# A change to a kernel

A Trainium2 kernel in raw Bass. Each change is traced through the code before it is run; then its result is given, and at the end why.

## The inputs

From the reference program:

~~~python
D_MODEL = 1024
BATCH = 1
SEQ = 1024
DEPTH = 1
MIX_WIDTH = D_MODEL
POOL_WIDTH = MIX_WIDTH // 2
SGU_WIDTH = MIX_WIDTH - POOL_WIDTH
POOL_WINDOWS = (2, 4, 8, 16)
POOL_GROUPS = len(POOL_WINDOWS)
POOL_GROUP_DIM = POOL_WIDTH // POOL_GROUPS
SGU_CHUNK = 128
SGU_HEADS = 4
SGU_HEAD_DIM = SGU_WIDTH // SGU_HEADS
IN_PROJ_WIDTH = POOL_WIDTH + 2 * SGU_WIDTH
PEER_HEADS = 8
PEER_N_KEYS = 128
PEER_N_EXPERTS = PEER_N_KEYS * PEER_N_KEYS
PEER_D_KEY = 256
PEER_HALF = PEER_D_KEY // 2
PEER_TOPK = 16
PEER_TOKEN_BLOCK = 128
N_MOD = 6
EPS = 1e-6
kernel_name = "hybrid_pool_sgu_peer_adaln"
_drawn_inputs = setup_inputs
def setup_inputs(seed: int = 0) -> dict:
    key = jax.random.key(seed)
    ks = jax.random.split(key, 20)
    f = jnp.float32
    D = D_MODEL
    L = DEPTH
    nrm = lambda k, shape, s: jax.random.normal(k, shape, f) * s
    return {
        "x": nrm(ks[0], (BATCH, SEQ, D), 1.0),
        "c": nrm(ks[1], (BATCH, D), 1.0),
        "w_ada": nrm(ks[2], (L, D, N_MOD * D), 0.5 * D ** -0.5),
        "b_ada": nrm(ks[3], (L, N_MOD * D), 0.02),
        "g_norm1": 1.0 + nrm(ks[4], (L, D), 0.05),
        "w_in": nrm(ks[5], (L, D, IN_PROJ_WIDTH), D ** -0.5),
        "w_pool": nrm(ks[6], (L, POOL_GROUPS, POOL_GROUP_DIM, POOL_GROUP_DIM), POOL_GROUP_DIM ** -0.5),
        "pool_scale": 1.0 + nrm(ks[7], (L, POOL_WIDTH), 0.1),
        "sgu_ln_g": 1.0 + nrm(ks[8], (L, SGU_WIDTH), 0.05),
        "sgu_ln_b": nrm(ks[9], (L, SGU_WIDTH), 0.02),
        "w_spatial": nrm(ks[10], (L, SGU_HEADS, SGU_CHUNK, SGU_CHUNK), SGU_CHUNK ** -0.5),
        "b_spatial": 1.0 + nrm(ks[11], (L, SGU_HEADS, SGU_CHUNK), 0.05),
        "w_out": nrm(ks[12], (L, MIX_WIDTH, D), MIX_WIDTH ** -0.5),
        "g_norm2": 1.0 + nrm(ks[13], (L, D), 0.05),
        "w_query": nrm(ks[14], (L, D, PEER_HEADS * PEER_D_KEY), D ** -0.5),
        "sub_keys": nrm(ks[15], (L, PEER_HEADS, 2, PEER_N_KEYS, PEER_HALF), PEER_HALF ** -0.5),
        "expert_down": nrm(ks[16], (L, PEER_N_EXPERTS, D), D ** -0.5),
        "expert_up": nrm(ks[17], (L, PEER_N_EXPERTS, D), PEER_HEADS ** -0.5),
        "g_final": 1.0 + nrm(ks[18], (D,), 0.05),
    }
def setup_inputs(seed=0):
    import zlib
    import numpy as np
    out = dict(_drawn_inputs(seed))
    spreads = {}
    factors = {'g_norm1': 2.98,
     'pool_scale': 2.839,
     'sgu_ln_g': 6.421,
     'sgu_ln_b': 27.971,
     'b_spatial': 4.462,
     'g_norm2': 14.271}
    for name, (base, spread) in spreads.items():
        noise = np.random.default_rng([zlib.crc32(name.encode()), seed]).standard_normal(out[name].shape)
        drawn = base * np.exp(spread * noise) if base else spread * noise
        out[name] = __import__('jax').numpy.asarray(drawn.astype(out[name].dtype))
    for name, factor in factors.items():
        out[name] = (out[name] * factor).astype(out[name].dtype)
    return out
~~~

## The kernel

This version passes the check below. Parts that the changes do not touch are left out, as marked.

~~~python
from contextlib import ExitStack
import numpy as np
import concourse.bass as bass
from concourse import mybir
F32 = mybir.dt.float32
U32 = mybir.dt.uint32
BF16 = mybir.dt.bfloat16
ALU = mybir.AluOpType
ACT = mybir.ActivationFunctionType
AX_X = mybir.AxisListType.X
P = 128
D = 1024
SEQ = 1024
TILES = SEQ // P
KC = D // P
HALF = 512
POOL_WINDOWS = (2, 4, 8, 16)
GROUPS = len(POOL_WINDOWS)
IN_WIDTH = 3 * HALF
N_MOD = 6
HEADS = 8
SIDES = 2 * HEADS
KEYS = 128
TOPK = 16
SLOTS = HEADS * TOPK
EPS = 1e-6
LOWEST = -3.0e38
PAIR = 2
PAIRS = HEADS // PAIR
RING = 8
TURN = PAIR * TOPK
ROWS_STEP = 15
ROUTE_STEPS = 18
COPY_SLOT = 2
# ... lines 35 to 40 stand in the diff
C_FIRST = P
C_BAND = C_FIRST + GROUPS * P
C_PREV = C_BAND + GROUPS * P
C_TRIL = C_PREV + GROUPS * P
C_IOTA = C_TRIL + P
C_EPS = C_IOTA + TOPK
C_ALL = C_EPS + 1
def shape_constants():
    out = np.zeros((P, C_ALL), np.float32)
    out[:, C_IDENT:C_IDENT + P] = np.eye(P)
    s, t = np.arange(P)[:, None], np.arange(P)[None, :]
    for g, w in enumerate(POOL_WINDOWS):
        near = (s <= t) & (s > t - w)
        eye = (s == t).astype(np.float32)
        out[:, C_FIRST + g * P:C_FIRST + (g + 1) * P] = near / np.minimum(t + 1.0, w) - eye
        out[:, C_BAND + g * P:C_BAND + (g + 1) * P] = near / float(w) - eye
        out[:, C_PREV + g * P:C_PREV + (g + 1) * P] = (s - P > t - w) / float(w)
    out[:, C_TRIL:C_TRIL + P] = s <= t
    out[:, C_IOTA:C_EPS] = np.arange(TOPK)
    out[:, C_EPS] = EPS
    return out
def build(nc, x, c, w_ada, b_ada, g_norm1, w_in, w_pool, pool_scale, sgu_ln_g, sgu_ln_b, w_spatial_t,
          b_spatial, w_out, g_norm2, w_query_t, sub_keys_t, experts, g_final, constants, x1_dram, out):
    with ExitStack() as ctx:
        def sb(name, shape, dt=F32):
            return ctx.enter_context(nc.sbuf_tensor(name, shape, dt))
        def sem(name):
            return ctx.enter_context(nc.semaphore(name))
# ... lines 69 to 76 stand in the diff
        squares = region_a[:, SPARE + D:SPARE + 2 * D]
        x1_fin = region_a[:, SPARE + 2 * D:SPARE + 3 * D]
        y = region_a[:, SPARE + 3 * D:SPARE + 4 * D]
        region_b = sb("region_b", [P, 16 * 1024])
        key_map = region_b[:, :].rearrange("p (k n) -> p k n", k=KC)
        ADA_W = KC * HALF
        ada_stage = [region_b[:, (2 + i) * ADA_W:(3 + i) * ADA_W].rearrange("p (k n) -> p k n", k=KC)
                     for i in range(2)]
        at = [0]
        def temp(n):
            at[0] += n
            assert at[0] <= 2 * ADA_W
            return region_b[:, at[0] - n:at[0]]
        x_in = temp(D)
        x_res = temp(D)
        h = temp(D)
        h_t = temp(D).rearrange("p (k t) -> p k t", k=KC)
        mixed_t = temp(D).rearrange("p (k t) -> p k t", k=KC)
# ... lines 95 to 100 left out
        mod = sb("mod", [P, N_MOD, D])
        mod_rows = mod[:, :, :].rearrange("p m d -> p (m d)")
        SHIFT1, SCALE1, GATE1, SHIFT2, SCALE2, GATE2 = range(N_MOD)
        gf = sb("gf", [P, D])
        const = sb("const", [P, C_ALL])
        ident = const[:, C_IDENT:C_IDENT + P]
        band_cur = const[:, C_FIRST:C_FIRST + GROUPS * P]
        band_gen = const[:, C_BAND:C_BAND + GROUPS * P]
        band_prev = const[:, C_PREV:C_PREV + GROUPS * P]
# ... lines 110 to 118 left out
        p_scale = sb("p_scale", [P, GROUPS])
        c_cols = sb("c_cols", [P, KC])
        c_act = sb("c_act", [P, KC])
        x1_next = sb("x1_next", [P, D])
        h2_next = sb("h2_next", [P, D])
        h2_t = sb("h2_t", [P, KC, P])
        ones = h2_t[:, 0, :]
        ada_sum = [h2_t[:, 1:5, :].rearrange("p k t -> p (k t)"),
                   mixed_t[:, 0:4, :].rearrange("p k t -> p (k t)")]
        g1, g2 = x1_next, h2_next
        diag = sb("diag", [P, RING, P])
# ... lines 130 to 149 left out
        stat = sb("stat", [P, 16])
# ... lines 151 to 154 left out
        banks = [ctx.enter_context(nc.psum_tensor(f"banks{i}", [P, D], F32)) for i in range(4)]
        ps_wide = banks[0]
        ps_v, ps_a = banks[1][:, 0:HALF], banks[1][:, HALF:D]
        ps_u, ps_pool = banks[2][:, 0:HALF], banks[2][:, HALF:D]
        ps_y, ps_sgu = banks[3][:, 0:HALF], banks[3][:, HALF:D]
        ps_ada = [banks[3][:, 0:HALF], banks[3][:, HALF:D]]
        ps_fold = [banks[1], banks[2]]
# ... lines 162 to 165 left out
        s_b_ada = sem("b_ada_loaded")
# ... lines 167 to 172 left out
        s_x_in = sem("x_in_loaded")
        s_x_res = sem("x_res_loaded")
        s_cact = sem("c_act_ready")
        s_ones = sem("ones_ready")
        s_acc = sem("ada_sum_steps")
        s_ada_ps = sem("ada_psum_ready")
        s_mod = sem("mod_rows_ready")
        s_scales = sem("scales_folded")
# ... lines 181 to 183 left out
        s_norm1 = sem("norm1_steps")
# ... lines 185 to 200 left out
        s_mixed = sem("mixed_ready")
        s_o = sem("out_psum_ready")
        s_x1 = sem("x1_steps")
        s_x1_st = sem("x1_stored")
        s_x1_free = sem("x1_free")
        s_wq = [sem(f"w_query{n}_loaded") for n in range(4)]
        s_keys = sem("keys_loaded")
        s_fold = sem("fold_psum_ready")
        s_fold_a = sem("key_map_by_act")
        s_fold_v = sem("key_map_by_vector")
        s_x1n = sem("x1_next_loaded")
        s_ssq2 = sem("ssq2_ready")
        s_norm2 = sem("norm2_steps")
# ... lines 214 to 217 left out
        s_score_sb = sem("score_ready")
        s_route = sem("route_steps")
        s_staged = sem("rows_staged")
        s_exp = sem("exp_ready")
        s_h2c = sem("h2_cur_ready")
        s_row = [sem(f"expert_row{r}_landed") for r in range(RING)]
        s_free = sem("ring_slots_free")
        s_dots = sem("dots_ready")
        s_gelu = sem("gelu_ready")
        s_weight = sem("weights_ready")
        s_diag = sem("diags_ready")
        s_zeroed = sem("sums_zeroed")
        s_sum = sem("sums_ready")
# ... lines 231 to 237 stand in the diff
        out_v = out.rearrange("b (t p) d -> (b t) p d", p=P)
        ada_v = w_ada.rearrange("l (p k) n -> (l p) k n", k=KC)
        w_in_v = w_in.rearrange("l (k p) n -> p (l k) n", p=P)
        w_out_v = w_out.rearrange("l (k p) n -> p (l k) n", p=P)
        block = ctx.enter_context(nc.Block())
        def spread(row, n):
            return row.rearrange("a n -> (a n)")[0:n].partition_broadcast(P)
        def apart(engine):
            engine.nop(nofuse=True)
        def mod_before(t):
            return 2 * N_MOD if isinstance(t, int) and t > TILES - 2 else EARLY + t
        @block.sync
        def _(sp):
            sp.sem_inc(s_x1_free, OPEN)
            sp.sem_inc(s_y_free, OPEN)
            sp.dma_start(c_cols[:, :], c.rearrange("b (p k) -> (b p) k", k=KC)).then_inc(s_const, 16)
# ... lines 254 to 263 stand in the diff
            sp.dma_start(mod[0:1, :, :].rearrange("p m d -> p (m d)"), b_ada.unsqueeze(0)).then_inc(s_b_ada, 16)
            sp.dma_start(g1[:, :], g_norm1.partition_broadcast(P)).then_inc(s_g1, 16)
            sp.dma_start(x_in, x_v[0]).then_inc(s_x_in, 16)
            load_ada(2)
            load_ada(3)
            for n, col in enumerate((2 * HALF, 0, HALF)):
                sp.dma_start(w_in_sb[:, :, col:col + HALF], w_in_v[:, :, col:col + HALF]).then_inc(s_w_in[n], 16)
# ... lines 271 to 276 stand in the diff
                         w_pool.rearrange("l g c d -> c (l g) d")).then_inc(s_small, 16)
# ... lines 278 to 295 stand in the diff
            with sp.Fori(2, TILES - 1) as t:
                mixer_loads(t)
                load_ada_late(t)
# ... lines 299 to 324 stand in the diff
                sp.wait_ge(s_out, 16 * (t + 1))
                sp.sem_inc(s_y_free, 1)
            sp.wait_ge(s_h2c, 1)
            with sp.Fori(0, TILES - 1) as t:
                expert_loads(t, False)
            expert_loads(TILES - 1, True)
        @block.gpsimd
        def _(pool):
            pool.sem_inc(s_turned, OPEN)
            nc.gpsimd.memset(a_prev, 0.0).then_inc(s_init, 1)
            def turn_pool_state(t):
                pool.wait_ge(s_pool, t + 1)
                apart(pool)
                nc.gpsimd.tensor_copy(a_prev, a_cur)
                nc.gpsimd.tensor_copy(band_cur, band_gen).then_inc(s_turned, 1)
            with pool.Fori(0, TILES - 1) as t:
                turn_pool_state(t)
            def gather_turn(t, q):
                turn = t * PAIRS + q
                for i in range(PAIR):
                    pool.wait_ge(s_route, OPEN + ROUTE_STEPS * turn + ROWS_STEP)
                    pool.wait_ge(s_free, turn * TURN + i * TOPK + 1)
                    apart(pool)
                    nc.gpsimd.tensor_copy(row_stage[i][:, :],
                                          expert_rows[:, bass.ds((q * PAIR + i) * TOPK, TOPK)]).then_inc(s_staged, 1)
                    pool.wait_ge(s_staged, turn * PAIR + i + 1)
                    for k in range(TOPK):
                        s = i * TOPK + k
                        pool.wait_ge(s_free, turn * TURN + s + 1)
                        apart(pool)
                        nc.gpsimd.indirect_dma_start(
                            ring[:, s % RING, :], None, experts,
                            bass.IndirectOffsetOnAxis(ap=row_stage[i][:, k:k + 1], axis=0),
                        ).then_inc(s_row[s % RING], 16)
            pool.wait_ge(s_fold, SIDES)
            with pool.Fori(0, TILES) as t:
                with pool.Fori(0, PAIRS) as q:
                    gather_turn(t, q)
        @block.tensor
# ... lines 364 to 383 stand in the diff
                pe.wait_ge(s_h, t + 1)
                for k in range(KC):
                    last = nc.tensor.transpose(ps_wide[:, k * P:(k + 1) * P], h[:, k * P:(k + 1) * P], ident)
                    if k % 4 == 3:
                        last.then_inc(s_tr, 1)
            def projection(t):
                pe.wait_ge(s_ht, 2 * (t + 1))
                if isinstance(t, int) and t == 0:
                    pe.wait_ge(s_w_in[0], 16)
                for k in range(KC):
                    last = nc.tensor.matmul(ps_v, h_t[:, k, :], w_in_sb[:, k, 2 * HALF:3 * HALF],
                                            start=(k == 0), stop=(k == KC - 1))
                last.then_inc(s_v, 1)
                if isinstance(t, int) and t == 0:
                    pe.wait_ge(s_w_in[1], 16)
                for k in range(KC):
                    last = nc.tensor.matmul(ps_a, h_t[:, k, :], w_in_sb[:, k, 0:HALF],
                                            start=(k == 0), stop=(k == KC - 1))
                last.then_inc(s_a, 1)
                if isinstance(t, int) and t == 0:
                    pe.wait_ge(s_w_in[2], 16)
                for g in range(GROUPS):
                    for k in range(KC):
                        last = nc.tensor.matmul(ps_u[:, g * P:(g + 1) * P],
                                                w_in_sb[:, k, HALF + g * P:HALF + (g + 1) * P], h_t[:, k, :],
                                                start=(k == 0), stop=(k == KC - 1))
                last.then_inc(s_u, 1)
            def mix(t):
                pe.wait_ge(s_a_sb, t + 1)
                pe.wait_ge(s_turned, OPEN + t)
                for g in range(GROUPS):
                    cols = slice(g * P, (g + 1) * P)
                    nc.tensor.matmul(ps_pool[:, cols], a_cur[:, cols], band_cur[:, cols], start=True, stop=False)
                    last = nc.tensor.matmul(ps_pool[:, cols], a_prev[:, cols], band_prev[:, cols],
                                            start=False, stop=True)
                last.then_inc(s_pool, 1)
                pe.wait_ge(s_ln, 6 * (t + 1))
                for g in range(GROUPS):
                    cols = slice(g * P, (g + 1) * P)
                    last = nc.tensor.matmul(ps_sgu[:, cols], vn[:, cols], w_sp_t[:, cols], start=True, stop=True)
                last.then_inc(s_sgu, 1)
                pe.wait_ge(s_pooled, t + 1)
                pe.wait_ge(s_mod, mod_before(t))
                for g in range(GROUPS):
# ... lines 428 to 439 stand in the diff
            spread_early(4)
            spread_early(5)
            pe.wait_ge(s_small, 96)
            pe.wait_ge(s_masked, 1)
            pe.wait_ge(s_init, 1)
            pe.wait_ge(s_w_out, 16)
            def mixer_iteration(t):
                pe.wait_ge(s_x1, OPEN + 2 * (t - 1))
                transposes(t)
                mix(t - 1)
                projection(t)
            with pe.Fori(1, TILES - 1) as t:
                mixer_iteration(t)
                spread_late(t)
            mixer_iteration(TILES - 1)
# ... lines 455 to 461 stand in the diff
                for k in range(KC):
                    last = nc.tensor.matmul(ps_fold[s % 2][:, k * KEYS:(k + 1) * KEYS],
                                            wq_t[:, s, k * P:(k + 1) * P], keys_t[:, s, :], start=True, stop=True)
                last.then_inc(s_fold, 1)
            def transposes2(t):
                pe.wait_ge(s_h2, t + 1)
                for k in range(KC):
                    last = nc.tensor.transpose(ps_h2[:, k * P:(k + 1) * P], h2_next[:, k * P:(k + 1) * P], ident)
                    if k % 4 == 3:
                        last.then_inc(s_tr2, 1)
            def scores(t, q):
                pe.wait_ge(s_h2t, 2 * (t + 1))
                pe.wait_ge(s_score_sb, OPEN + t * PAIRS + q)
                for k in range(KC):
                    last = nc.tensor.matmul(ps_score, h2_t[:, k, :], key_map[:, k, bass.ds(q * 4 * KEYS, 4 * KEYS)],
                                            start=(k == 0), stop=(k == KC - 1))
# ... lines 478 to 483 left out
            def add_expert(turn, s):
                pe.wait_ge(s_diag, turn * TURN + s + 1)
                for n in range(2):
                    last = nc.tensor.matmul(ps_sum[:, n * HALF:(n + 1) * HALF], diag[:, s % RING, :],
                                            ring[:, s % RING, D + n * HALF:D + (n + 1) * HALF],
                                            start=False, stop=False, skip_group_check=True)
                last.then_inc(s_free, 1)
            pe.wait_ge(s_fold_a, SIDES)
            pe.wait_ge(s_fold_v, SIDES)
# ... lines 493 to 497 left out
            def expert_tile(t, last):
                pe.wait_ge(s_fin, OPEN + 4 * t)
# ... lines 500 to 510 left out
            with pe.Fori(0, TILES - 1) as t:
                expert_tile(t, False)
            expert_tile(TILES - 1, True)
        @block.scalar
        def _(act):
            act.sem_inc(s_score_sb, OPEN)
            act.wait_ge(s_const, 32)
            nc.scalar.activation(c_act[:, :], c_cols[:, :], ACT.Silu).then_inc(s_cact, 1)
            def root(mean_sq, out_col, steps, base, scale):
                act.wait_ge(steps, base + 1)
                nc.scalar.activation(out_col, mean_sq, ACT.Sqrt, bias=eps, scale=scale).then_inc(steps, 1)
            def square1(t):
                act.wait_ge(s_x_in, 16 * (t + 1))
                act.wait_ge(s_tr, 2 * t)
                nc.scalar.activation(h, x_in, ACT.Square, accum_out=stat[:, 0:1]).then_inc(s_ssq1, 1)
                root(stat[:, 0:1], stat[:, 1:2], s_ssq1, 2 * t, 1.0 / D)
            def copy_h_t(t):
                for n in range(2):
                    act.wait_ge(s_tr, 2 * t + n + 1)
                    act.wait_ge(s_u, t)
                    nc.scalar.copy(h_t[:, 4 * n:4 * n + 4, :].rearrange("p k t -> p (k t)"),
                                   ps_wide[:, n * HALF:(n + 1) * HALF]).then_inc(s_ht, 1)
            def copy_pooled(t):
                act.wait_ge(s_pool, t + 1)
                act.wait_ge(s_y, OPEN + t)
                nc.scalar.copy(pooled_t, ps_pool).then_inc(s_pooled, 1)
            def copy_a_u(t):
                act.wait_ge(s_ln, 6 * t + 2)
                nc.scalar.activation(stat[:, 12:13], v_mean_var[:, 1:2], ACT.Sqrt, bias=eps).then_inc(s_v_root, 1)
                act.wait_ge(s_a, t + 1)
                act.wait_ge(s_turned, OPEN + t)
                nc.scalar.copy(a_cur, ps_a).then_inc(s_a_sb, 1)
                act.wait_ge(s_u, t + 1)
                act.wait_ge(s_mixed, 2 * t)
                nc.scalar.copy(u_t, ps_u).then_inc(s_u_sb, 1)
            square1(0)
            copy_h_t(0)
            square1(1)
            copy_a_u(0)
            with act.Fori(1, TILES - 1) as t:
                copy_h_t(t)
                copy_pooled(t - 1)
                square1(t + 1)
                copy_a_u(t)
            copy_h_t(TILES - 1)
# ... lines 556 to 561 stand in the diff
            act.wait_ge(s_mixed, 2 * TILES)
            for s in range(SIDES):
# ... lines 564 to 576 stand in the diff
                    nc.scalar.copy(h2_t[:, 4 * n:4 * n + 4, :].rearrange("p k t -> p (k t)"),
                                   ps_h2[:, n * HALF:(n + 1) * HALF]).then_inc(s_h2t, 1)
            def copy_score(t, q):
                turn = t * PAIRS + q
                act.wait_ge(s_score, turn + 1)
                act.wait_ge(s_route, OPEN + ROUTE_STEPS * turn)
                nc.scalar.copy(score[:, :, :].rearrange("p b k -> p (b k)"), ps_score).then_inc(s_score_sb, 1)
            def expert_weight(turn, q, s):
                act.wait_ge(s_dots, turn * TURN + s + 1)
                nc.scalar.activation(act_out[:, s:s + 1], act_in[:, s:s + 1], ACT.Gelu).then_inc(s_gelu, 1)
                act.wait_ge(s_gelu, turn * TURN + s + 1)
                nc.scalar.mul(weight[:, s:s + 1], gate[:, bass.ds(q * TURN + s, 1)],
                              act_out[:, s:s + 1]).then_inc(s_weight, 1)
# ... lines 590 to 592 left out
            def exp_logits(turn):
                act.wait_ge(s_route, OPEN + ROUTE_STEPS * turn + 10)
                nc.scalar.activation(expd, logits, ACT.Exp).then_inc(s_exp, 1)
            def expert_turn(t, q, t_next=None, q_next=None):
                turn = t * PAIRS + q
                act.wait_ge(s_route, OPEN + ROUTE_STEPS * (turn + 1))
                for s in range(TURN):
                    expert_weight(turn, q, s)
                    if t_next is not None and s == COPY_SLOT:
                        copy_score(t_next, q_next)
                    if t_next is not None and s == EXP_SLOT:
                        exp_logits(turn + 1)
            def expert_tile(t, last):
                with act.Fori(0, PAIRS - 1) as q:
                    expert_turn(t, q, t, q + 1)
                if last:
                    expert_turn(t, PAIRS - 1)
                else:
                    square2(t + 1)
                    copy_h2_t(t + 1)
                    expert_turn(t, PAIRS - 1, t + 1, 0)
# ... lines 614 to 620 stand in the diff
            with act.Fori(0, TILES - 1) as t:
                expert_tile(t, False)
            expert_tile(TILES - 1, True)
        @block.vector
        def _(dve):
            dve.sem_inc(s_x1, OPEN)
            dve.sem_inc(s_route, OPEN)
# ... lines 628 to 634 stand in the diff
                    else:
                        dve.wait_ge(s_acc, base + k)
# ... lines 637 to 660 stand in the diff
                    copy_early(j - 1)
            copy_early(3)
            dve.wait_ge(s_mod, 4)
            dve.wait_ge(s_g1, 16)
            fold_gain(SCALE1, g1[:, :])
            def mask_w_spatial():
                dve.wait_ge(s_small, 96)
                w_sp_v = w_sp_t.rearrange("p (g t) -> p g t", g=GROUPS)
                nc.vector.tensor_tensor(w_sp_v, w_sp_v, tril_t.unsqueeze(1).to_broadcast([P, GROUPS, P]),
                                        ALU.mult).then_inc(s_masked, 1)
            def norm1(t):
                dve.wait_ge(s_ssq1, 2 * (t + 1))
                nc.vector.reciprocal(stat[:, 2:3], stat[:, 1:2]).then_inc(s_norm1, 1)
                dve.wait_ge(s_norm1, 2 * t + 1)
                nc.vector.scalar_tensor_tensor(out=h, in0=x_in, scalar=stat[:, 2:3], in1=mod[:, SCALE1, :],
                                               op0=ALU.mult, op1=ALU.mult).then_inc(s_norm1, 1)
                dve.wait_ge(s_norm1, 2 * t + 2)
                nc.vector.tensor_tensor(h, h, mod[:, SHIFT1, :], ALU.add).then_inc(s_h, 1)
            def layer_norm_v(t):
# ... lines 680 to 682 left out
                apart(dve)
                nc.vector.bn_aggr(v_mean_var[:, :], v_stats[:, :]).then_inc(s_ln, 1)
                dve.wait_ge(s_v_root, t + 1)
                nc.vector.reciprocal(stat[:, 13:14], stat[:, 12:13]).then_inc(s_ln, 1)
                dve.wait_ge(s_ln, 6 * t + 3)
                dve.wait_ge(s_sgu, t)
                nc.vector.tensor_scalar(vn, ps_v, v_mean_var[:, 0:1], stat[:, 13:14],
# ... lines 690 to 693 left out
                nc.vector.tensor_tensor(vn, vn, ln_b[:, :], ALU.add).then_inc(s_ln, 1)
            def mix(t):
                dve.wait_ge(s_sgu, t + 1)
                nc.vector.tensor_tensor(gated, ps_sgu, b_sp, ALU.add).then_inc(s_gated, 1)
                dve.wait_ge(s_gated, t + 1)
                dve.wait_ge(s_u_sb, t + 1)
                dve.wait_ge(s_o, OPEN + t)
                nc.vector.tensor_tensor(mixed_t[:, GROUPS:KC, :].rearrange("p g t -> p (g t)"), gated, u_t,
                                        ALU.mult).then_inc(s_mixed, 1)
                dve.wait_ge(s_y, OPEN + t + 1)
                nc.vector.tensor_tensor(mixed_t[:, 0:GROUPS, :], ps_y.rearrange("p (g t) -> p g t", g=GROUPS),
                                        p_scale[:, :].unsqueeze(2).to_broadcast([P, GROUPS, P]),
                                        ALU.mult).then_inc(s_mixed, 1)
            def residual1(t):
                dve.wait_ge(s_o, OPEN + t + 1)
                dve.wait_ge(s_x1_free, OPEN + t)
                nc.vector.tensor_tensor(x1, ps_wide[:, :], mod[:, GATE1, :], ALU.mult).then_inc(s_x1, 1)
                dve.wait_ge(s_x1, OPEN + 2 * t + 1)
                dve.wait_ge(s_x_res, 16 * (t + 1))
# ... lines 713 to 724 stand in the diff
                mix(t - 1)
                norm1(t + 1)
                residual1(t - 1)
                layer_norm_v(t)
                sum_late(t)
                copy_late(t)
            mix(TILES - 2)
            residual1(TILES - 2)
            layer_norm_v(TILES - 1)
            mix(TILES - 1)
            residual1(TILES - 1)
            nc.vector.memset(ln_b[:, 0:HALF // 2], 0.0).then_inc(s_zeroed, 1)
# ... lines 737 to 746 stand in the diff
                nc.vector.reciprocal(stat[:, 6:7], stat[:, 5:6]).then_inc(s_norm2, 1)
                dve.wait_ge(s_norm2, 2 * t + 1)
                nc.vector.scalar_tensor_tensor(out=h2_next[:, :], in0=x1_next[:, :], scalar=stat[:, 6:7],
# ... lines 750 to 755 stand in the diff
                    dve.wait_ge(s_score_sb, OPEN + t * PAIRS + q + 1)
                    apart(dve)
                    for b in range(4):
                        last = nc.vector.max(top_s[:, b, 0:8], score[:, b, :])
                    last.then_inc(s_route, 1)
                    return
                dve.wait_ge(s_route, OPEN + base + n)
                if n in (1, 2, 3, 5, 6, 7, 8):
                    apart(dve)
                if n == 1:
                    for b in range(4):
                        nc.vector.max_index(top_i[:, b, 0:8], top_s[:, b, 0:8], score[:, b, :])
                        last = nc.vector.match_replace(score2[:, b, :], top_s[:, b, 0:8], score[:, b, :], LOWEST)
# ... lines 769 to 774 left out
                elif n == 4:
                    nc.vector.tensor_copy(top_f[:, :, :], top_i[:, :, :])
                    s_v4 = top_s[:, :, :].rearrange("p (h e) k -> p h e k", e=2)
                    for i in range(PAIR):
                        last = nc.vector.tensor_tensor(
                            cand[:, i, :].rearrange("p (a b) -> p a b", a=TOPK),
                            s_v4[:, i, 0, :].unsqueeze(2).to_broadcast([P, TOPK, TOPK]),
                            s_v4[:, i, 1, :].unsqueeze(1).to_broadcast([P, TOPK, TOPK]), ALU.add)
# ... lines 783 to 803 left out
                elif n == 11:
                    for i in range(PAIR):
                        for e, onehot in enumerate((cand, cand2)):
# ... lines 807 to 810 left out
                elif n == 12:
                    for i in range(PAIR):
                        for e, onehot in enumerate((cand, cand2)):
# ... lines 814 to 816 left out
                elif n == 13:
                    for e, onehot in enumerate((cand, cand2)):
                        last = nc.vector.tensor_reduce(
                            found[:, e, :, :].rearrange("p h k -> p (h k)"),
                            onehot[:, :, :].rearrange("p h (k a) -> p (h k) a", a=TOPK), AX_X, ALU.add)
                elif n == ROWS_STEP - 1:
                    last = nc.vector.scalar_tensor_tensor(
                        out=expert_rows[:, bass.ds(q * TURN, TURN)],
                        in0=found[:, 0, :, :].rearrange("p h k -> p (h k)"), scalar=float(KEYS),
                        in1=found[:, 1, :, :].rearrange("p h k -> p (h k)"), op0=ALU.mult, op1=ALU.add)
                elif n == ROWS_STEP:
                    dve.wait_ge(s_exp, t * PAIRS + q + 1)
                    last = nc.vector.tensor_reduce(sums[:, 0, :], exp_v, AX_X, ALU.add)
                elif n == ROWS_STEP + 1:
                    last = nc.vector.reciprocal(sums[:, 1, :], sums[:, 0, :])
                else:
                    last = nc.vector.tensor_tensor(
                        gate[:, bass.ds(q * TURN, TURN)].rearrange("p (h k) -> p h k", h=PAIR), exp_v,
                        sums[:, 1, :].unsqueeze(2).to_broadcast([P, PAIR, TOPK]), ALU.mult)
                last.then_inc(s_route, 1)
            def dot(turn, s):
                dve.wait_ge(s_row[s % RING], 16 * (turn * (TURN // RING) + s // RING + 1))
                down = ring[:, s % RING, 0:D]
                nc.vector.tensor_tensor_reduce(down, down, h2_cur, 1.0, 0.0,
                                                      ALU.mult, ALU.add, act_in[:, s:s + 1]).then_inc(s_dots, 1)
            def take_h2(t):
                dve.wait_ge(s_tr2, 2 * (t + 1))
# ... lines 844 to 855 stand in the diff
                dve.wait_ge(s_rms, t + 1)
                nc.vector.scalar_tensor_tensor(out=y, in0=y, scalar=stat[:, 10:11], in1=gf[:, :],
                                               op0=ALU.mult, op1=ALU.mult).then_inc(s_fin, 2)
            def expert_turn(t, q, t_next=None, q_next=None):
                turn = t * PAIRS + q
                dve.wait_ge(s_h2c, t + 1)
                for s in range(TURN):
                    dot(turn, s)
                    if t_next is None:
                        continue
                    if 0 <= s - ROUTE_SLOT < ROWS_STEP:
                        route_step(s - ROUTE_SLOT, t_next, q_next)
                    if s in (GATE_SLOT, GATE_SLOT + 2, GATE_SLOT + 4):
                        route_step(ROWS_STEP + (s - GATE_SLOT) // 2, t_next, q_next)
            def expert_tile(t, last):
                with dve.Fori(0, PAIRS - 1) as q:
                    expert_turn(t, q, t, q + 1)
                if last:
                    expert_turn(t, PAIRS - 1)
                else:
                    norm2(t + 1)
# ... lines 877 to 886 stand in the diff
def kernel(x, c, w_ada, b_ada, g_norm1, w_in, w_pool, pool_scale, sgu_ln_g, sgu_ln_b, w_spatial, b_spatial,
           w_out, g_norm2, w_query, sub_keys, expert_down, expert_up, g_final):
    import concourse.bacc as bacc
    from concourse.bass_utils import run_bass_kernel_spmd
    rows = np.ascontiguousarray
    arrays = {
        "x": rows(x), "c": rows(c), "w_ada": rows(w_ada), "b_ada": rows(b_ada).reshape(-1),
        "g_norm1": rows(g_norm1).reshape(-1), "w_in": rows(w_in), "w_pool": rows(w_pool),
        "pool_scale": rows(np.asarray(pool_scale).reshape(GROUPS, P).T),
        "sgu_ln_g": rows(sgu_ln_g).reshape(-1), "sgu_ln_b": rows(sgu_ln_b).reshape(-1),
        "w_spatial_t": rows(np.transpose(np.asarray(w_spatial)[0], (2, 0, 1))).reshape(P, GROUPS * P),
        "b_spatial": rows(b_spatial).reshape(-1),
        "w_out": rows(w_out), "g_norm2": rows(g_norm2).reshape(-1),
        "w_query_t": rows(np.transpose(np.asarray(w_query)[0].reshape(D, SIDES, P), (2, 1, 0))),
        "sub_keys_t": rows(np.transpose(np.asarray(sub_keys)[0].reshape(SIDES, KEYS, P), (2, 0, 1))),
# ... lines 902 to 907 left out
    x1_dram = nc.dram_tensor("x1_scratch", (TILES, P, D), F32).ap()
    out = nc.dram_tensor("out", (1, SEQ, D), F32, kind="ExternalOutput").ap()
    build(nc, *handles, x1_dram, out)
    result = run_bass_kernel_spmd(nc, [arrays], core_ids=[0])
    return result.results[0]["out"]
~~~

## The check

Each version is built for the chip and then run in the instruction-level simulator with its race detector on. The run must end, and the outputs must be finite and agree with the reference within bounds. A version can fail by a data race, a semaphore race, a deadlock, NaN or inf, wrong values, a read of memory that it has not written, or a refusal by the build. The simulator fills memory that was never written with NaN and refuses most reads of bytes that still belong to an earlier tile.

## Change 1, to the kernel above

~~~diff
--- before.py
+++ after.py
@@ -35,6 +35,7 @@
 ROUTE_SLOT = 3
 EXP_SLOT = 18
 GATE_SLOT = 22
+ADA_STEPS = KC + 1
 EARLY = 6
 OPEN = 1
 C_IDENT = 0
@@ -69,8 +70,9 @@
         region_a = sb("region_a", [P, 20 * 1024])
         w_in_sb = region_a[:, 0:KC * IN_WIDTH].rearrange("p (k n) -> p k n", k=KC)
         w_out_sb = region_a[:, KC * IN_WIDTH:KC * (IN_WIDTH + D)].rearrange("p (k n) -> p k n", k=KC)
-        wq_t = region_a[:, 0:SIDES * D].rearrange("p (s d) -> p s d", s=SIDES)
-        keys_t = region_a[:, SIDES * D:SIDES * D + SIDES * KEYS].rearrange("p (s k) -> p s k", s=SIDES)
+        keys_t = region_a[:, 0:SIDES * KEYS].rearrange("p (s k) -> p s k", s=SIDES)
+        wq_t = region_a[:, SIDES * KEYS:SIDES * (KEYS + D)].rearrange("p (s d) -> p s d", s=SIDES)
+        WQ_PARTS = (0, 2, 6, 10, SIDES)
         ring = region_a[:, 0:RING * 2 * D].rearrange("p (r n) -> p r n", r=RING)
         SPARE = RING * 2 * D
         h2_cur = region_a[:, SPARE:SPARE + D]
@@ -231,7 +233,7 @@
         s_fin = sem("final_steps")
         s_ssq3 = sem("ssq3_ready")
         s_rms = sem("final_norm_steps")
-        s_x1f = sem("x1_final_loaded")
+        s_x1f = sem("x1_final_copied")
         s_out = sem("out_stored")
         s_y_free = sem("y_free")
         x_v = x.rearrange("b (t p) d -> (b t) p d", p=P)
@@ -254,10 +256,13 @@
             sp.dma_start(const[:, :], constants).then_inc(s_const, 16)
             def load_ada(j):
                 if j >= 2:
-                    sp.wait_ge(s_acc, KC * (j - 1))
+                    sp.wait_ge(s_acc, ADA_STEPS * (j - 1))
                 sp.dma_start(ada_stage[j % 2], ada_v[:, :, j * HALF:(j + 1) * HALF]).then_inc(s_ada_w[j % 2], 16)
+            def load_x_in(t):
+                sp.wait_ge(s_norm1, 2 * t)
+                sp.dma_start(x_in, x_v[t]).then_inc(s_x_in, 16)
             def load_ada_late(t):
-                sp.wait_ge(s_acc, KC * (EARLY - 1 + t))
+                sp.wait_ge(s_acc, ADA_STEPS * (EARLY - 1 + t))
                 sp.dma_start(ada_stage[0], ada_v[:, :, bass.ds((EARLY - 1 + t) * HALF, HALF)]).then_inc(s_ada_w[0], 16)
             load_ada(0)
             load_ada(1)
@@ -271,6 +276,7 @@
             sp.dma_start(w_sp_t, w_spatial_t).then_inc(s_small, 16)
             sp.dma_start(ln_g, sgu_ln_g.partition_broadcast(P)).then_inc(s_small, 16)
             sp.dma_start(ln_b[:, :], sgu_ln_b.partition_broadcast(P)).then_inc(s_small, 16)
+            load_x_in(1)
             load_ada(4)
             load_ada(5)
             sp.dma_start(w_pool_sb.rearrange("p (g d) -> p g d", g=GROUPS),
@@ -278,18 +284,19 @@
             sp.dma_start(b_sp, b_spatial.partition_broadcast(P)).then_inc(s_small, 16)
             sp.dma_start(p_scale[:, :], pool_scale).then_inc(s_small, 16)
             sp.dma_start(w_out_sb, w_out_v).then_inc(s_w_out, 16)
+            def load_x_res(t):
+                if not isinstance(t, int) or t >= 1:
+                    sp.wait_ge(s_x1, OPEN + 2 * t)
+                sp.dma_start(x_res, x_v[t]).then_inc(s_x_res, 16)
             def mixer_loads(t):
-                sp.wait_ge(s_norm1, 2 * t)
-                sp.dma_start(x_in, x_v[t]).then_inc(s_x_in, 16)
-                if not isinstance(t, int) or t >= 2:
-                    sp.wait_ge(s_x1, OPEN + 2 * (t - 1))
-                sp.dma_start(x_res, x_v[t - 1]).then_inc(s_x_res, 16)
+                load_x_in(t)
+                load_x_res(t - 1)
             def store_x1(t):
                 sp.wait_ge(s_x1, OPEN + 2 * (t + 1))
                 sp.dma_start(x1_dram[t], x1).then_inc(s_x1_st, 16)
                 sp.wait_ge(s_x1_st, 16 * (t + 1))
                 sp.sem_inc(s_x1_free, 1)
-            mixer_loads(1)
+            load_x_res(0)
             load_ada_late(1)
             sp.dma_start(g2[:, :], g_norm2.partition_broadcast(P)).then_inc(s_rows, 16)
             sp.dma_start(gf[:, :], g_final.partition_broadcast(P)).then_inc(s_rows, 16)
@@ -299,26 +306,22 @@
                 store_x1(t - 2)
             mixer_loads(TILES - 1)
             store_x1(TILES - 3)
-            sp.wait_ge(s_x1, OPEN + 2 * (TILES - 1))
-            sp.dma_start(x_res, x_v[TILES - 1]).then_inc(s_x_res, 16)
+            load_x_res(TILES - 1)
             store_x1(TILES - 2)
+            sp.wait_ge(s_scales, 1)
+            sp.dma_start(x1_next[:, :], x1_dram[0]).then_inc(s_x1n, 16)
             sp.wait_ge(s_u, TILES)
-            in_w_in = KC * IN_WIDTH // D
-            wq_v = w_query_t
-            for n in range(3):
-                a, b = n * in_w_in // 3, (n + 1) * in_w_in // 3
-                sp.dma_start(wq_t[:, a:b, :], wq_v[:, a:b, :]).then_inc(s_wq[n], 16)
-            sp.wait_ge(s_o, OPEN + TILES)
+            assert SIDES * KEYS + WQ_PARTS[3] * D <= KC * IN_WIDTH
             sp.dma_start(keys_t, sub_keys_t).then_inc(s_keys, 16)
-            sp.dma_start(wq_t[:, in_w_in:SIDES, :], wq_v[:, in_w_in:SIDES, :]).then_inc(s_wq[3], 16)
+            for n in range(4):
+                if n == 3:
+                    sp.wait_ge(s_o, OPEN + TILES)
+                a, b = WQ_PARTS[n:n + 2]
+                sp.dma_start(wq_t[:, a:b, :], w_query_t[:, a:b, :]).then_inc(s_wq[n], 16)
             store_x1(TILES - 1)
-            sp.wait_ge(s_scales, 2)
-            sp.dma_start(x1_next[:, :], x1_dram[0]).then_inc(s_x1n, 16)
             def expert_loads(t, last):
-                sp.wait_ge(s_fin, OPEN + 4 * t)
-                sp.dma_start(x1_fin, x1_dram[t]).then_inc(s_x1f, 16)
                 if not last:
-                    sp.wait_ge(s_norm2, 2 * (t + 1))
+                    sp.wait_ge(s_x1f, t + 1)
                     sp.dma_start(x1_next[:, :], x1_dram[t + 1]).then_inc(s_x1n, 16)
                 sp.wait_ge(s_fin, OPEN + 4 * (t + 1))
                 sp.dma_start(out_v[t], y).then_inc(s_out, 16)
@@ -364,20 +367,18 @@
         def _(pe):
             pe.sem_inc(s_y, OPEN)
             pe.sem_inc(s_o, OPEN)
-            def spread_ada(row, total, bank):
-                nc.tensor.matmul(bank, ones, total, start=True, stop=False)
-                nc.tensor.matmul(bank, ones[0:1, :], row, start=False, stop=True).then_inc(s_ada_ps, 1)
+            def spread_ada(total, bank):
+                nc.tensor.matmul(bank, ones, total, start=True, stop=True).then_inc(s_ada_ps, 1)
             def spread_early(j):
-                pe.wait_ge(s_acc, KC * (j + 1))
+                pe.wait_ge(s_acc, ADA_STEPS * (j + 1))
                 if j >= 2:
                     pe.wait_ge(s_mod, j - 1)
-                spread_ada(mod[0:1, j // 2, (j % 2) * HALF:(j % 2 + 1) * HALF], ada_sum[j % 2], ps_ada[j % 2])
+                spread_ada(ada_sum[j % 2], ps_ada[j % 2])
             def spread_late(t):
-                pe.wait_ge(s_acc, KC * (EARLY + t))
+                pe.wait_ge(s_acc, ADA_STEPS * (EARLY + t))
                 pe.wait_ge(s_mixed, 2 * t)
-                spread_ada(mod_rows[0:1, bass.ds((EARLY - 1 + t) * HALF, HALF)], ada_sum[0], ps_y)
+                spread_ada(ada_sum[0], ps_y)
             pe.wait_ge(s_ones, 1)
-            pe.wait_ge(s_b_ada, 16)
             for j in range(4):
                 spread_early(j)
             def transposes(t):
@@ -428,12 +429,14 @@
                     cols = slice(g * P, (g + 1) * P)
                     last = nc.tensor.matmul(ps_y[:, cols], w_pool_sb[:, cols], pooled_t[:, cols], start=True, stop=True)
                 last.then_inc(s_y, 1)
-                pe.wait_ge(s_mixed, 2 * (t + 1))
-                for n in range(2):
-                    for i, k in enumerate([*range(GROUPS, KC), *range(GROUPS)]):
-                        last = nc.tensor.matmul(ps_wide[:, n * HALF:(n + 1) * HALF], mixed_t[:, k, :],
-                                                w_out_sb[:, k, n * HALF:(n + 1) * HALF],
-                                                start=(i == 0), stop=(i == KC - 1))
+                for part in (0, 1):
+                    pe.wait_ge(s_mixed, 2 * t + 1 + part)
+                    for n in range(2):
+                        for i in range(GROUPS):
+                            k = (1 - part) * GROUPS + i
+                            last = nc.tensor.matmul(ps_wide[:, n * HALF:(n + 1) * HALF], mixed_t[:, k, :],
+                                                    w_out_sb[:, k, n * HALF:(n + 1) * HALF],
+                                                    start=(part == 0 and i == 0), stop=(part == 1 and i == GROUPS - 1))
                 last.then_inc(s_o, 1)
             transposes(0)
             projection(0)
@@ -455,7 +458,8 @@
             mix(TILES - 1)
             pe.wait_ge(s_keys, 16)
             for s in range(SIDES):
-                pe.wait_ge(s_wq[s // 4], 16)
+                if s in WQ_PARTS:
+                    pe.wait_ge(s_wq[WQ_PARTS.index(s)], 16)
                 if s >= 2:
                     pe.wait_ge(s_fold_a, s - 1)
                     pe.wait_ge(s_fold_v, s - 1)
@@ -556,6 +560,15 @@
             copy_pooled(TILES - 2)
             copy_a_u(TILES - 1)
             copy_pooled(TILES - 1)
+            def square2(t):
+                act.wait_ge(s_x1n, 16 * (t + 1))
+                if not isinstance(t, int) or t > 0:
+                    act.wait_ge(s_h2c, t)
+                nc.scalar.activation(h2_next[:, :], x1_next[:, :], ACT.Square,
+                                     accum_out=stat[:, 4:5]).then_inc(s_ssq2, 1)
+                root(stat[:, 4:5], stat[:, 5:6], s_ssq2, 2 * t, 1.0 / D)
+            act.wait_ge(s_scales, 2)
+            square2(0)
             act.wait_ge(s_o, OPEN + TILES)
             act.wait_ge(s_gated, TILES)
             act.wait_ge(s_x1, OPEN + 2 * TILES)
@@ -564,13 +577,6 @@
                 act.wait_ge(s_fold, s + 1)
                 nc.scalar.copy(key_map[:, 0:4, s * KEYS:(s + 1) * KEYS],
                                ps_fold[s % 2][:, 0:HALF].rearrange("p (k n) -> p k n", k=4)).then_inc(s_fold_a, 1)
-            def square2(t):
-                act.wait_ge(s_x1n, 16 * (t + 1))
-                if not isinstance(t, int) or t > 0:
-                    act.wait_ge(s_h2c, t)
-                nc.scalar.activation(h2_next[:, :], x1_next[:, :], ACT.Square,
-                                     accum_out=stat[:, 4:5]).then_inc(s_ssq2, 1)
-                root(stat[:, 4:5], stat[:, 5:6], s_ssq2, 2 * t, 1.0 / D)
             def copy_h2_t(t):
                 for n in range(2):
                     act.wait_ge(s_tr2, 2 * t + n + 1)
@@ -614,7 +620,7 @@
                 act.wait_ge(s_fin, OPEN + 4 * t + 2)
                 nc.scalar.activation(squares, y, ACT.Square, accum_out=stat[:, 8:9]).then_inc(s_ssq3, 1)
                 root(stat[:, 8:9], stat[:, 9:10], s_ssq3, 2 * t, 1.0 / D)
-            square2(0)
+            act.wait_ge(s_x1_free, OPEN + TILES)
             copy_h2_t(0)
             copy_score(0, 0)
             exp_logits(0)
@@ -628,7 +634,7 @@
             dve.sem_inc(s_fin, OPEN)
             dve.wait_ge(s_cact, 1)
             nc.vector.memset(ones, 1.0).then_inc(s_ones, 1)
-            def sum_ada(stage, total, base):
+            def sum_ada(stage, total, row, base):
                 for k in range(KC):
                     if k == 0:
                         step = nc.vector.tensor_scalar(total, stage[:, k, :], c_act[:, k:k + 1], None, ALU.mult)
@@ -637,24 +643,29 @@
                         step = nc.vector.scalar_tensor_tensor(out=total, in0=stage[:, k, :], scalar=c_act[:, k:k + 1],
                                                               in1=total, op0=ALU.mult, op1=ALU.add)
                     step.then_inc(s_acc, 1)
+                dve.wait_ge(s_acc, base + KC)
+                nc.vector.tensor_tensor(total[0:1, :], total[0:1, :], row, ALU.add).then_inc(s_acc, 1)
             def sum_early(j):
                 dve.wait_ge(s_ada_w[j % 2], 16 * (j // 2 + 1))
                 if j >= 2:
                     dve.wait_ge(s_ada_ps, j - 1)
-                sum_ada(ada_stage[j % 2], ada_sum[j % 2], KC * j)
+                sum_ada(ada_stage[j % 2], ada_sum[j % 2], mod_rows[0:1, j * HALF:(j + 1) * HALF], ADA_STEPS * j)
             def copy_early(j):
                 dve.wait_ge(s_ada_ps, j + 1)
                 nc.vector.tensor_copy(mod[:, j // 2, (j % 2) * HALF:(j % 2 + 1) * HALF],
                                       ps_ada[j % 2]).then_inc(s_mod, 1)
             def sum_late(t):
                 dve.wait_ge(s_ada_w[0], 16 * (EARLY // 2 + t))
-                sum_ada(ada_stage[0], ada_sum[0], KC * (EARLY - 1 + t))
+                sum_ada(ada_stage[0], ada_sum[0], mod_rows[0:1, bass.ds((EARLY - 1 + t) * HALF, HALF)],
+                        ADA_STEPS * (EARLY - 1 + t))
             def copy_late(t):
                 dve.wait_ge(s_ada_ps, EARLY + t)
+                apart(dve)
                 nc.vector.tensor_copy(mod_rows[:, bass.ds((EARLY - 1 + t) * HALF, HALF)], ps_y).then_inc(s_mod, 1)
             def fold_gain(row, gain):
                 nc.vector.scalar_tensor_tensor(out=mod[:, row, :], in0=mod[:, row, :], scalar=1.0,
                                                in1=gain, op0=ALU.add, op1=ALU.mult).then_inc(s_scales, 1)
+            dve.wait_ge(s_b_ada, 16)
             for j in range(4):
                 sum_early(j)
                 if j > 0:
@@ -713,12 +724,12 @@
                 nc.vector.tensor_tensor(x1, x1, x_res, ALU.add).then_inc(s_x1, 1)
             dve.wait_ge(s_scales, 1)
             norm1(0)
+            norm1(1)
             sum_early(4)
             copy_early(4)
             sum_early(5)
             copy_early(5)
             mask_w_spatial()
-            norm1(1)
             layer_norm_v(0)
             dve.wait_ge(s_mod, EARLY)
             with dve.Fori(1, TILES - 1) as t:
@@ -737,10 +748,6 @@
             dve.wait_ge(s_mod, 2 * N_MOD)
             dve.wait_ge(s_rows, 32)
             fold_gain(SCALE2, g2[:, :])
-            for s in range(SIDES):
-                dve.wait_ge(s_fold, s + 1)
-                nc.vector.tensor_copy(key_map[:, 4:8, s * KEYS:(s + 1) * KEYS],
-                                      ps_fold[s % 2][:, HALF:D].rearrange("p (k n) -> p k n", k=4)).then_inc(s_fold_v, 1)
             dve.wait_ge(s_scales, 2)
             def norm2(t):
                 dve.wait_ge(s_ssq2, 2 * (t + 1))
@@ -750,6 +757,11 @@
                                                in1=mod[:, SCALE2, :], op0=ALU.mult, op1=ALU.mult).then_inc(s_norm2, 1)
                 dve.wait_ge(s_norm2, 2 * t + 2)
                 nc.vector.tensor_tensor(h2_next[:, :], h2_next[:, :], mod[:, SHIFT2, :], ALU.add).then_inc(s_h2, 1)
+            norm2(0)
+            for s in range(SIDES):
+                dve.wait_ge(s_fold, s + 1)
+                nc.vector.tensor_copy(key_map[:, 4:8, s * KEYS:(s + 1) * KEYS],
+                                      ps_fold[s % 2][:, HALF:D].rearrange("p (k n) -> p k n", k=4)).then_inc(s_fold_v, 1)
             def route_step(n, t, q):
                 base = ROUTE_STEPS * (t * PAIRS + q)
                 if n == 0:
@@ -844,12 +856,16 @@
                 if not isinstance(t, int) or t > 0:
                     dve.wait_ge(s_dots, t * SLOTS)
                 nc.vector.tensor_copy(h2_cur, h2_next[:, :]).then_inc(s_h2c, 1)
+            def take_x1(t):
+                if not isinstance(t, int) or t > 0:
+                    dve.wait_ge(s_fin, OPEN + 4 * t)
+                nc.vector.tensor_copy(x1_fin, x1_next[:, :]).then_inc(s_x1f, 1)
             def finish(t):
                 dve.wait_ge(s_sum, t + 1)
                 dve.wait_ge(s_y_free, OPEN + t)
                 nc.vector.tensor_tensor(y, ps_sum[:, :], mod[:, GATE2, :], ALU.mult).then_inc(s_fin, 1)
                 dve.wait_ge(s_fin, OPEN + 4 * t + 1)
-                dve.wait_ge(s_x1f, 16 * (t + 1))
+                dve.wait_ge(s_x1f, t + 1)
                 nc.vector.tensor_tensor(y, y, x1_fin, ALU.add).then_inc(s_fin, 1)
                 dve.wait_ge(s_ssq3, 2 * (t + 1))
                 nc.vector.reciprocal(stat[:, 10:11], stat[:, 9:10]).then_inc(s_rms, 1)
@@ -877,10 +893,12 @@
                     expert_turn(t, PAIRS - 1, t + 1, 0)
                     take_h2(t + 1)
                 finish(t)
-            norm2(0)
+                if not last:
+                    take_x1(t + 1)
             for n in range(ROUTE_STEPS):
                 route_step(n, 0, 0)
             take_h2(0)
+            take_x1(0)
             with dve.Fori(0, TILES - 1) as t:
                 expert_tile(t, False)
             expert_tile(TILES - 1, True)
~~~

### Trace

1. The hunks, in order.
 - Constant `ADA_STEPS` = 9.
 - `keys_t` moves to region_a 0..2048 and `wq_t` to 2048..18432; `WQ_PARTS` is (0,2,6,10,16).
 - `s_x1f` is renamed and now counts copies.
 - SP: `load_ada` waits count in 9s; new `load_x_in`, with tile 1 loaded early; `load_x_res`; `x1_next` is loaded earlier; weight loads are regrouped; `x1_fin` is no longer loaded by DMA.
 - PE: `spread_ada` becomes one matmul; the output projection is split in two parts; the fold waits follow `WQ_PARTS`.
 - ACT: `square2(0)` comes before the fold; `s_x1_free` is awaited before `copy_h2_t(0)`.
 - DVE: the bias is added into `total[0:1]`; `norm1(1)` and `norm2(0)` come earlier; `take_x1` is new.

2. Region_a bytes. w_in holds floats 0..12288 and w_out 12288..20480. Weight parts 0 to 2 end at 2048+10*1024 = 12288, so the assert holds with equality. They are issued after `sp.wait_ge(s_u, TILES)`, which follows PE's last read of w_in. Part 3 covers 12288..18432 and waits for `s_o` 9, the last output projection. Closed.

3. Fold waits. `s in WQ_PARTS` is true for s = 0, 2, 6, 10, and the index gives semaphores 0, 1, 2, 3. Sides 6..9 lie in part 2 and 10..15 in part 3. Each semaphore carries one DMA and waits for the full 16.

4. Does a later writer reach `wq_t` too soon? `ring` is 0..16384, and Pool waits `s_fold` 16. `h2_cur` (16384..17408) is written by `take_h2(0)`, after DVE waited `s_fold` 16. `squares` (17408..18432) is written by ACT, which also waited `s_fold` 16. `x1_fin` (18432..19456) overlaps only w_out, and DVE passed `s_o` 9 in `residual1(7)`. All closed.

5. Ada counters. Each block does 8 steps plus the bias add. Block j has base 9j; its last wait is `base + KC` and it ends at 9j+9. `spread_early(j)` waits for 9(j+1). `load_ada(2)` waits for 9, the end of block 0, which used stage 0. Late t=1 has base 9*6 = 54, load wait 54 and PE wait 63. Late t=6 has base 99, ends at 108, and PE waits for 108. `s_ada_w[0]` at t=1 is 64, after three early loads and one late. Closed.

6. Bias value and ordering. `ones` sums 128 partitions, and the bias was added to partition 0 only, so every output row gets it once. The row is `mod_rows[0:1, j*HALF..]`, the same bytes as `mod[j//2, (j%2)*HALF..]`. DVE waits `s_b_ada` 16 before the first read, and `copy_early(j)` overwrites the row only after `s_ada_ps` j+1, which depends on the add. The late row (5+t) is likewise still the bias until `copy_late(t)`. Both inputs start at partition 0. The add waits for step 8, so its read of `total` is ordered.

7. Reuse of `ada_sum`. Block 2 waits for `s_ada_ps` 1. Late t=1 follows `copy_early(4)`, which waited for 5; late t follows `copy_late(t-1)`. The bank write in `spread_early(4)` waits `s_mod` 3, and `copy_early(2)` was the third copy. Closed.

8. Early `norm1(1)`: can it deadlock? It needs `s_ssq1` 4. ACT runs `square1(0)`, `copy_h_t(0)`, `square1(1)`; the last needs `s_x_in` 32 and `s_tr` 2. PE gives `s_tr` 2 after `s_h` 1, from `norm1(0)`. SP reaches `load_x_in(1)` with `s_norm1` 2, before `load_ada(4)`. The DVE blocks behind `norm1(1)` feed none of these. `h` was transposed before ACT overwrote it. `load_x_in(2)` waits for 4, which `norm1(1)` gives. No cycle.

9. `load_x_res`. Tile 0 has no wait. In the loop at t=2, tile 1 waits for `s_x1` 3, after `residual1(0)`. Tile 7 waits for 15, after `residual1(6)`. `norm1(3)` at DVE t=2 needs `x_in` 3, whose SP trip follows trip 2. That trip contains `load_x_res(1)` (needs `residual1(0)`), `load_ada_late(2)` (needs 63, late block 1) and `store_x1(0)`; all come from DVE trip 1. Closed.

10. Split projection. Part 0 takes k = 4..7 at `s_mixed` 2t+1, and DVE's first increment of tile t is `mixed_t[:, GROUPS:KC]`. Part 1 takes k = 0..3 at 2t+2. Start is set once per n and stop once; the two n lie in different banks, so neither start clears the other's bits, as the Trainium skill's PSUM page describes zero regions per bank and quadrant.

11. Can part 0 overwrite `ps_wide` before ACT has copied the transposes of tile t+1? PE waits `s_pooled` t+1 first. ACT runs `copy_h_t(t+1)` before `copy_pooled(t)`, and the Trainium skill's TensorE page calls ACT strict FIFO. For tile 7, `residual1(6)` must have read the bank: DVE runs it before `mix(7)`, hence before `s_mixed` 15. DVE's second half needs `s_y`, which PE increments before either part. No race, no cycle.

12. Early `x1_next`. It aliases `g1`, and `s_scales` 1 is the increment of the fold that reads `g1`. `x1_dram[0]` was stored and `s_x1_st` awaited on SP. ACT's `square2(0)` writes `h2_next`, which aliases `g2`; ACT waits `s_scales` 2, the fold that reads `g2`. That fold needs `s_mod` 12 and `s_rows` 32, both fed before.

13. Order of the fold phase. DVE now stands in `norm2(0)` until ACT finishes `square2(0)`. ACT needs only `s_x1n` 16 and `s_scales` 2, both given earlier. PE then waits on `s_fold_v`, which follows. `stat` columns 4, 5, 6 belong to norm2 alone in the printed lines.

14. Lost implication: `s_x1n` no longer implies that the store of x1 tile 7 ended. The placement of `x1` is in left-out lines. ACT waits `s_x1_free` 9 before `copy_h2_t(0)`; OPEN plus eight increments reach 9. `copy_score(0, 0)` follows on ACT, and DVE's route steps wait for `s_score_sb`, so gathers and diagonals come after it too. Before that wait, the newly early writes are `h2_next` and `stat` only; the key_map copies had no such ordering before either, since the old `square2(0)` followed them. Nothing printed fails here.

15. `take_x1`. Tile 0 copies `x1_next` after `norm2(0)` read it; `s_x1f` = 1 then lets SP load tile 1. `square2(1)` waits for `s_x1n` 32. After `finish(0)`, `take_x1(1)` waits `s_fin` 5, so the add that read `x1_fin` has completed. By then `x1_next` holds tile 1, as `norm2(1)` already depended on it. In the middle, t=3: SP waits `s_x1f` 4, given after `finish(2)`, and in its previous trip it had waited `s_fin` 13, also from `finish(2)`. At the last, `take_x1(7)` ends the sixth trip, `finish(7)` waits for 8, and SP loads nothing more. Removing the `s_norm2` wait is covered, since norm2(t) precedes `take_x1(t)` on DVE and its reads ended by `s_norm2` 2t+2.

16. Hidden PE lines before the expert tiles hold the calls for tile 0. They follow the printed `s_fold_a` and `s_fold_v` waits, and `s_h2` 1 arriving earlier only satisfies a wait sooner.

17. Weighing. No fault was met. The riskiest new access is part 0 of the output projection into `ps_wide`, closed by `pe.wait_ge(s_pooled, t + 1)`; next is the early `x1_next` load, closed by `sp.wait_ge(s_scales, 1)`. The remaining doubt is the unseen placement of `x1`, guarded by the ACT wait. The forecast is a pass.

Verdict before the run: it passes the check (chance of passing: 86 in 100).

### Result

The version passed the check.

## Why change 1 passed

A near version failed with a data race:

~~~text
RaceCondition: Single-core race (core 0)
WRITE(diag) without proper synchronization with prior op READ(diag) that updates x1_stored to 128, but this WRITE only waited on x1_stored >= 112. The prior op is SDMA packets on HWDGE queue of SP (qSPDynamicHW) engines 0,1,2,3,4,5,6,7,8,9,10,11,12,13,14,15 (#57 on engine 0).
Prior Instruction I-159 :  SP DMACopy wait:S[x1_steps]>=17 out=[dt.float32@x1_scratch_set+917504:[[1024, 128], [1, 1024]]] in=[dt.float32@diag_set:[[1024, 128], [1, 1024]]] queue=qSPDynamicHW mode=Copy oob_is_err=True cce_op=AluOpType.bypass single_packet=False ant_dge_precooked=True  update:S[x1_stored]+=16
[cut]
~~~

From that version to this one:

~~~diff
--- before.py
+++ after.py
@@ -621,4 +621,5 @@
                 nc.scalar.activation(squares, y, ACT.Square, accum_out=stat[:, 8:9]).then_inc(s_ssq3, 1)
                 root(stat[:, 8:9], stat[:, 9:10], s_ssq3, 2 * t, 1.0 / D)
+            act.wait_ge(s_x1_free, OPEN + TILES)
             copy_h2_t(0)
             copy_score(0, 0)
@@ -660,4 +661,5 @@
             def copy_late(t):
                 dve.wait_ge(s_ada_ps, EARLY + t)
+                apart(dve)
                 nc.vector.tensor_copy(mod_rows[:, bass.ds((EARLY - 1 + t) * HALF, HALF)], ps_y).then_inc(s_mod, 1)
             def fold_gain(row, gain):
~~~

The riskiest edit is the earlier load of `x1_next`. In the old code SP issued it after `store_x1(TILES - 1)`. ACT's `square2(0)` waited on `s_x1n`, so everything behind it followed the end of the last x1 store. Now `x1_next` is loaded before that store, and `s_x1n` no longer says so.

The near version's message shows why this matters. The store of tile 7 waits `x1_steps` >= 17, reads `diag` and brings `x1_stored` to 128, while a later write to `diag` had only 112 behind it, seven stores of 16. So `x1` lies in the memory of `diag`.

`act.wait_ge(s_x1_free, OPEN + TILES)` restores the order. Its value is 9, and SP makes the ninth increment only after `s_x1_st` reaches 128. `copy_score(0, 0)` follows that wait on ACT, and DVE's first route step waits for `s_score_sb`, so routing, gathers and expert weights all come later.

The writer of `diag` is in left-out lines, so its exact chain is likely, not read. The near version also lacked `apart(dve)` in `copy_late`, but the message names `diag` and `x1_stored`, which ties to the ACT wait.

The rule comes from the message: an engine's compute write must be ordered after the completion of the DMA that reads those bytes, here by its full count of 128. The Trainium skill's DMA page likewise makes the full completion count the only proof that a DMA has finished.

On a chip. No chip run of this version is shown, and a pass in the simulator leaves that open.

The trace in hindsight. The forecast was right. Step 14 decided it: it saw that `s_x1n` had lost its meaning and closed the gap with the `s_x1_free` wait of 9. Step 17 ranked this only as the remaining doubt, behind the split projection.

Step 14: "the newly early writes are h2_next and stat only" is false; the load of `x1_next` is also a newly early write, and SP issues it before the last store.

Step 15: "take_x1(7) ends the sixth trip" is false; the loop runs t = 0 to 6, so it ends the seventh.

Step 14 on the diagonals and step 16 rested on left-out lines. The pass settles, for the simulator, the placement of `x1`, which the near message puts in `diag`.

To carry over. When a load is moved ahead of a store on the issuing queue, list what its semaphore used to imply for later engines, and check that another wait with the store's full count still stands before the stored buffer's memory is reused.
